# A change to a kernel

A Trainium2 kernel in raw Bass. Each change is traced through the code before it is run; then its result is given, and at the end why.

## The inputs

From the reference program:

~~~python
D_MODEL = 1024
BATCH = 1
SEQ = 256
DEPTH = 2
CHUNK = 64
N_EVEN = (DEPTH + 1) // 2
N_ODD = DEPTH // 2
EPS = 1e-6
ATT_HEADS = 8
ATT_HEAD_DIM = 64
ATT_WIDTH = ATT_HEADS * ATT_HEAD_DIM
ATT_LEFT_CHUNKS = 8
ATT_BAND = (ATT_LEFT_CHUNKS + 1) * CHUNK
ATT_MAX_REL = 128
POOL_WINDOWS = (2, 4, 8, 16)
POOL_GROUPS = 4
POOL_GROUP_DIM = 128
POOL_WIDTH = POOL_GROUPS * POOL_GROUP_DIM
SGU_BLOCK = 128
SGU_GROUPS = 4
SGU_GROUP_DIM = 128
SGU_WIDTH = SGU_GROUPS * SGU_GROUP_DIM
SB_HEADS = 8
SB_HEAD_DIM = 64
SB_WIDTH = SB_HEADS * SB_HEAD_DIM
SB_QBLOCK = 128
EVEN_IN = 3 * ATT_WIDTH + POOL_WIDTH
EVEN_MIX = ATT_WIDTH + POOL_WIDTH
ODD_IN = 2 * SGU_WIDTH + 3 * SB_WIDTH
ODD_MIX = SGU_WIDTH + SB_WIDTH
N_GROUPS = 4
N_EXP_PER_GROUP = 8
TOP_K = 2
EXPERT_FF = 256
kernel_name = "hybrid_chunk_stream_hmoe"
_drawn_inputs = setup_inputs
def setup_inputs(seed: int = 0) -> dict:
    key = jax.random.key(seed)
    ks = jax.random.split(key, 24)
    f32 = jnp.float32
    def nrm(k, shape, scale):
        return jax.random.normal(k, shape, f32) * scale
    def gain(k, shape):
        return 1.0 + 0.1 * jax.random.normal(k, shape, f32)
    G, E, F = N_GROUPS, N_EXP_PER_GROUP, EXPERT_FF
    return {
        "x": jax.random.normal(ks[0], (BATCH, SEQ, D_MODEL), f32),
        "mix_norm_even": gain(ks[1], (N_EVEN, D_MODEL)),
        "w_in_even": nrm(ks[2], (N_EVEN, D_MODEL, EVEN_IN), D_MODEL ** -0.5),
        "att_q_norm": gain(ks[3], (N_EVEN, ATT_HEAD_DIM)),
        "att_k_norm": gain(ks[4], (N_EVEN, ATT_HEAD_DIM)),
        "att_rel_bias": nrm(ks[5], (N_EVEN, ATT_HEADS, 2 * ATT_MAX_REL + 1), 0.5),
        "pool_w": nrm(ks[6], (N_EVEN, POOL_GROUPS, POOL_GROUP_DIM, POOL_GROUP_DIM), POOL_GROUP_DIM ** -0.5),
        "pool_scale": gain(ks[7], (N_EVEN, POOL_WIDTH)),
        "w_out_even": nrm(ks[8], (N_EVEN, EVEN_MIX, D_MODEL), EVEN_MIX ** -0.5),
        "mix_norm_odd": gain(ks[9], (N_ODD, D_MODEL)),
        "w_in_odd": nrm(ks[10], (N_ODD, D_MODEL, ODD_IN), D_MODEL ** -0.5),
        "sgu_v_norm": gain(ks[11], (N_ODD, SGU_WIDTH)),
        "sgu_w": nrm(ks[12], (N_ODD, SGU_GROUPS, SGU_BLOCK, SGU_BLOCK), SGU_BLOCK ** -0.5),
        "sgu_b": gain(ks[13], (N_ODD, SGU_GROUPS, SGU_BLOCK)),
        "w_out_odd": nrm(ks[14], (N_ODD, ODD_MIX, D_MODEL), ODD_MIX ** -0.5),
        "ffn_norm": gain(ks[15], (DEPTH, D_MODEL)),
        "w_router_group": nrm(ks[16], (DEPTH, D_MODEL, G), D_MODEL ** -0.5),
        "w_router_expert": nrm(ks[17], (DEPTH, D_MODEL, G * E), D_MODEL ** -0.5),
        "w_exp_gate": nrm(ks[18], (DEPTH, G, E, D_MODEL, F), D_MODEL ** -0.5),
        "w_exp_up": nrm(ks[19], (DEPTH, G, E, D_MODEL, F), D_MODEL ** -0.5),
        "w_exp_down": nrm(ks[20], (DEPTH, G, E, F, D_MODEL), F ** -0.5),
    }
def setup_inputs(seed=0):
    import zlib
    import numpy as np
    out = dict(_drawn_inputs(seed))
    spreads = {}
    factors = {}
    for name, (base, spread) in spreads.items():
        noise = np.random.default_rng([zlib.crc32(name.encode()), seed]).standard_normal(out[name].shape)
        drawn = base * np.exp(spread * noise) if base else spread * noise
        out[name] = __import__('jax').numpy.asarray(drawn.astype(out[name].dtype))
    for name, factor in factors.items():
        out[name] = (out[name] * factor).astype(out[name].dtype)
    return out
~~~

## The kernel

This version passes the check below. Parts that the changes do not touch are left out, as marked.

~~~python
from collections import namedtuple
import itertools
from contextlib import ExitStack
import concourse.bass as bass
from concourse import mybir
import numpy as np
F32 = mybir.dt.float32
F32R = mybir.dt.float32r
I32 = mybir.dt.int32
U32 = mybir.dt.uint32
ALU = mybir.AluOpType
ACT = mybir.ActivationFunctionType
AX = mybir.AxisListType
P = 128
S = 256
T = S // P
D = 1024
KD = D // P
HEADS, DH = 8, 64
PAIRS = HEADS // 2
W4 = 512
EPS = 1e-6
WINDOWS = (2, 4, 8, 16)
GROUPS, EXPERTS, FF = 4, 8, 256
NEG = -1e30
CH = 2048
RAW = 16
SPLIT = 2
HALF_CH = CH // 2
EVEN_BLOCKS = ("q", "k", "p", "v")
ODD_BLOCKS = ("q", "k", "vv", "u", "v")
EVEN_OUT = ((1, 1), (1, 0), (0, 0), (0, 1))
ODD_OUT = ((0, 1), (0, 0), (1, 0), (1, 1))
EACH = 4
SLOTS = P // EACH
ALL = GROUPS * EXPERTS
QUADS = ALL // EACH
GU_CHUNKS, DOWN_CHUNKS = KD, 4
PER_QUAD = GU_CHUNKS + DOWN_CHUNKS
QUARTER = D // DOWN_CHUNKS
QUARTERS_ADDED = {b: b + 1 for b in range(DOWN_CHUNKS)}
MOE_CHUNKS = QUADS * PER_QUAD
# ... lines 43 to 47 left out
CHUNKS = MOE1 + MOE_CHUNKS
MOE_C0 = (MOE0, MOE1)
def is_moe(c):
    return MOE0 <= c < PROJ1 or c >= MOE1
def mixer_no(c):
    return c if c < MOE0 else c - MOE_CHUNKS
def moe_no(c):
    return c - MOE0 if c < PROJ1 else c - MOE1 + MOE_CHUNKS
PLACES = RAW + 9
TILES_IN = 7
SPILL_AT = QUADS - 1
FREE_AFTER = ((OUT0 + 1.1, OUT0 + 1.1, OUT0 + 0.3, OUT0 - 0.5, OUT0 - 0.5, OUT0 + 2.1, OUT0 + 3.1),
              (OUT1 - 0.9, OUT1 + 1.1, OUT1 + 1.1, OUT1 + 0.5, OUT1 + 0.5, OUT1 + 2.1, OUT1 + 3.1))
def places():
    found, free, inside = [], [-1] * PLACES, [[] for _ in range(PLACES)]
    for c in range(CHUNKS):
# ... lines 64 to 69 left out
        place = min(open_to, key=lambda p: (free[p], p))
        before = inside[place][-1] if inside[place] and free[place] == inside[place][-1] else None
        found.append((place, len(inside[place]), before))
        inside[place].append(c)
        free[place] = c
    return found
PLACE = places()
BEHIND = min(c for c in range(CHUNKS) if MOE0 + SPILL_AT * PER_QUAD <= (PLACE[c][2] or 0) < PROJ1)
C_ID, C_NTRI, C_NONE, C_LT, C_IOTA, C_EPS, C_REV = 0, 128, 256, 384, 512, 545, 546
C_GAIN = 550
C_BOTH = 582
C_N = 618
ROUTER = GROUPS + EXPERTS * GROUPS
TILE = 64
def hybrid_kernel(nc, x_in, x_turned, stream, consts, even_pool, even_bias, even_cols, odd_sgu, odd_vgain,
                  routers, out):
    ctx = ExitStack()
    with ctx:
        def sem(name):
            return ctx.enter_context(nc.semaphore(name))
        def sems(tag, *names):
            return namedtuple(tag, names)(*[sem(f"{tag}_{n}") for n in names])
        base = -(-nc.sbuf_base // 32) * 32
        taken = [base]
        def fixed(name, shape, dt=F32):
            t = nc.alloc_sbuf_tensor_at(name, shape, dt, offset=taken[0])
            taken[0] += -(-4 * int(np.prod(shape[1:])) // 32) * 32
            return t
# ... lines 98 to 107 left out
        def at(name, shape, kib, dt=F32):
            return nc.alloc_sbuf_tensor_at(name, shape, dt, offset=arena + int(kib * 1024))
        late = [at(f"late{n}", [P, CH], kib) for n, kib in enumerate(range(10, 82, 8))]
        whi = at("whi", [P, SPLIT, CH], 50, F32R)
        ident = cst[:, C_ID:C_ID + P]
        negtri = cst[:, C_NTRI:C_NTRI + P]
        negones = cst[:, C_NONE:C_NONE + P]
        before = cst[:, C_LT:C_LT + P]
        iota0, iota1 = cst[:, C_IOTA:C_IOTA + ALL], cst[:, C_IOTA + 1:C_IOTA + 1 + SLOTS]
        eps = cst[:, C_EPS:C_EPS + 1]
        both_tiles = cst[:, C_BOTH:C_BOTH + GROUPS + ALL]
        falling = cst[:, C_REV:C_REV + GROUPS]
        psum = ctx.enter_context(nc.psum_tensor("psum", [P, 8, W4], F32))
        def bank(b, n=W4):
            return psum[:, b, 0:n]
        landed = [sem(f"landed{i}") for i in range(PLACES)]
        first_landed = sem("first_landed")
        hi_done, lo_done, w_used = sem("hi_done"), sem("lo_done"), sem("w_used")
        x_landed, cst_landed, out_written = sem("x_landed"), sem("cst_landed"), sem("out_written")
        moe_used = sem("moe_used")
        def chunk(c):
            place = PLACE[c][0]
            return raw[place][:] if place < RAW else late[place - RAW][:]
        def chunk_landed(eng, c):
            place, n, _ = PLACE[c]
            eng.wait_ge(landed[place], 16 * (n + 1))
        def load_chunk(sp, c):
            place, _, before_it = PLACE[c]
            if before_it is None:
                if place >= RAW:
                    late_free(sp, int(c >= PROJ1), place - RAW)
            elif is_moe(before_it):
                sp.wait_ge(moe_used, EACH * (moe_no(before_it) + 1))
            else:
                sp.wait_ge(w_used, 2 * mixer_no(before_it) + 2)
            sp.dma_start(chunk(c), stream[c]).then_inc(landed[place], 16)
        def late_free(sp, layer, n):
            out = mixer_no((OUT0, OUT1)[layer])
            if n in (3, 4):
                if layer == 0:
                    sp.wait_ge(ev.probs_turned, 6)
                else:
                    sp.wait_ge(od.av_done, 4)
            elif n == 2 and layer == 0:
# ... lines 152 to 158 left out
        def halves_of(c, part):
            n = mixer_no(c)
            return n, slice(part * HALF_CH, (part + 1) * HALF_CH)
        def split_hi(act, c, parts=(0, 1)):
            for part in parts:
                n, cols = halves_of(c, part)
                if c == 0 and part == 0:
                    act.wait_ge(first_landed, 16)
                else:
                    chunk_landed(act, c)
                if n >= SPLIT:
                    act.wait_ge(w_used, 2 * (n - SPLIT) + part + 1)
                nc.scalar.copy(whi[:, n % SPLIT, cols], chunk(c)[:, cols]).then_inc(hi_done, 1)
        def split_lo(dve, c, parts=(0, 1)):
            for part in parts:
                n, cols = halves_of(c, part)
                dve.wait_ge(hi_done, 2 * n + part + 1)
                nc.vector.tensor_tensor(raw_lo[PLACE[c][0]][:, cols], chunk(c)[:, cols],
                                        whi[:, n % SPLIT, cols].bitcast(F32), ALU.subtract).then_inc(lo_done, 1)
        def split_ready(pe, c, part):
            pe.wait_ge(lo_done, 2 * mixer_no(c) + part + 1)
        def three(out_ap, hi, lo, c, cols, first, last):
            w_hi, w_lo = whi[:, mixer_no(c) % SPLIT, cols], raw_lo[PLACE[c][0]][:, cols]
            nc.tensor.matmul(out_ap, hi, w_hi, start=first, stop=False)
            nc.tensor.matmul(out_ap, lo, w_hi, start=False, stop=False)
            return nc.tensor.matmul(out_ap, hi, w_lo, start=False, stop=last)
        dve_chain, dve_count = sem("dve_chain"), [0]
        def link(ins):
            dve_count[0] += 1
            ins.then_inc(dve_chain, 1)
            nc.vector.wait_ge(dve_chain, dve_count[0])
        zeros_ready = sem("zeros_ready")
        def keep_warm_pe(n):
            for _ in range(n):
                nc.tensor.matmul(bank(3), zeros[:], zeros[:].unsqueeze(1).to_broadcast([P, 4, P]), start=True, stop=True, skip_group_check=True)
        ssq, ss, rms, rstd = stat[:, 0:4], stat[:, 4:6], stat[:, 6:8], stat[:, 160:162]
        squared = [at("squared", [P, W4], 20)[:], bank(1)]
        norm = sems("norm", "ssq_ready", "ss_ready", "rms_ready", "rstd_ready", "turned", "hi_ready",
                    "lo_ready")
        def cols_of(nb):
            return slice(nb * W4, (nb + 1) * W4)
        def square_act(act, ph, nb, h_sem, h_before, tiles=range(T)):
            for t in tiles:
                n = 2 * nb + t
                if ph == 0:
                    act.wait_ge(h_sem, h_before + 16)
                else:
                    act.wait_ge(h_sem, h_before + (2 * nb + 2 if ph == 2 else max(n, 1) + 1))
                if ph or n:
                    act.wait_ge(norm.ssq_ready, 4 * ph + n)
                nc.scalar.activation(squared[ph % 2], h[:, t, cols_of(nb)], ACT.Square, accum_out=ssq[:, n:n + 1]
                                     ).then_inc(norm.ssq_ready, 1)
        def rms_act(act, ph):
            act.wait_ge(norm.ss_ready, ph + 1)
            if ph == 0:
                act.wait_ge(cst_landed, 16)
            nc.scalar.activation(rms, ss, ACT.Sqrt, bias=eps, scale=1.0 / D).then_inc(norm.rms_ready, 1)
        def ss_dve(dve, ph):
            dve.wait_ge(norm.ssq_ready, 4 * (ph + 1))
            nc.vector.tensor_tensor(ss, ssq[:, 0:2], ssq[:, 2:4], ALU.add).then_inc(norm.ss_ready, 1)
        def rstd_dve(dve, ph):
            if ph % 2 == 0:
                ss_dve(dve, ph)
            dve.wait_ge(norm.rms_ready, ph + 1)
            nc.vector.reciprocal(rstd, rms).then_inc(norm.rstd_ready, 1)
        def turn_pe(pe, h_sem, h_counts, banks=range(4)):
            for b in banks:
                if b in h_counts:
                    pe.wait_ge(h_sem, h_counts[b])
                for j in range(2):
                    for t in range(T):
                        k = 2 * b + j
                        mm = nc.tensor.transpose(psum[:, 4 + b, j * S + t * P:j * S + (t + 1) * P],
                                                 h[:, t, k * P:(k + 1) * P], ident)
                mm.then_inc(norm.turned, 1)
        def gain_col(ph, k):
            n = C_GAIN + KD * ph + k
            return cst[:, n:n + 1]
        xT = at("xT", [P, KD, S], 24)
        xT_landed = [sem("xT_landed0"), sem("xT_landed1")]
        def turned_part(ph, k):
            return xT[:, k, :] if ph == 0 else psum[:, 4 + k // 2, k % 2 * S:(k % 2 + 1) * S]
        def turned_hi(act, ph, hi, banks=range(4)):
            for b in banks:
                if ph == 0:
                    act.wait_ge(xT_landed[b // 2], 16)
                    act.wait_ge(cst_landed, 16)
                else:
                    act.wait_ge(norm.turned, 4 * (ph - 1) + b + 1)
                for k in (2 * b, 2 * b + 1):
                    ins = nc.scalar.activation(hi[:, k, :], turned_part(ph, k), ACT.Copy, scale=gain_col(ph, k))
                ins.then_inc(norm.hi_ready, 1)
        def turned_lo(dve, ph, hi, lo, banks=range(4)):
            for b in banks:
                dve.wait_ge(norm.hi_ready, 4 * (ph // 2) + b + 1)
                for k in (2 * b, 2 * b + 1):
                    ins = nc.vector.scalar_tensor_tensor(lo[:, k, :], turned_part(ph, k), gain_col(ph, k),
                                                         hi[:, k, :].bitcast(F32), ALU.mult, ALU.subtract)
                ins.then_inc(norm.lo_ready, 1)
        proj_out = [sem("proj_out0"), sem("proj_out1")]
        def project(pe, ph, layer, hi, lo, c0, nb, halves=(0, 1), parts=(0, 1)):
            for kh in halves:
# ... lines 261 to 263 left out
                for part in parts:
# ... lines 265 to 267 left out
                    for kk in (2 * part, 2 * part + 1):
                        k = 4 * kh + kk
                        for t in range(T):
                            mm = three(bank(2 * (nb % 2) + t), hi[:, k, t * P:(t + 1) * P],
                                       lo[:, k, t * P:(t + 1) * P], c, slice(kk * W4, (kk + 1) * W4),
                                       k == 0, k == KD - 1)
                    mm.then_inc(w_used, 1)
        def block_out(act, layer, c0, nb, dst, func=ACT.Copy):
            act.wait_ge(w_used, 2 * (mixer_no(c0) + 2 * nb + 2))
            if nb == 0:
                act.wait_ge(norm.rstd_ready, 2 * layer + 1)
            for t in range(T):
                nc.scalar.activation(dst[:, t, :], bank(2 * (nb % 2) + t), func, scale=rstd[:, t:t + 1]
                                     ).then_inc(proj_out[layer], 1)
# ... lines 282 to 296 left out
        def residual(dve, layer, c0, nb):
            for t in range(T):
                if nb == 1 and t == 0:
                    dve.wait_ge(first_tile_out, layer + 1)
                else:
                    dve.wait_ge(w_used, 2 * (mixer_no(c0) + nb + 3))
                cols = slice(nb * W4, (nb + 1) * W4)
                nc.vector.tensor_tensor(h[:, t, cols], bank(2 * nb + t), h[:, t, cols], ALU.add
                                        ).then_inc(res_added[layer], 1)
# ... lines 306 to 324 left out
        def even_pool_loads(pool):
            pool.dma_start(cols0, even_cols).then_inc(ev.cols_landed, 16)
            pool.wait_ge(norm.ssq_ready, 4)
            pool.dma_start(pb[0][:], even_bias[:, 0:HEADS * P].rearrange("p (j k) -> p j k", j=HEADS)
                           ).then_inc(ev.bias_landed, 16)
            pool.dma_start(pb[1][:], even_bias[:, HEADS * P:].rearrange("p (j k) -> p j k", j=HEADS)
                           ).then_inc(ev.bias_landed, 16)
            pool.wait_ge(ev.bias_landed, 32)
            nc.gpsimd.memset(pb[0][0:64, :, 64:128], NEG).then_inc(ev.bias_masked, 1)
            nc.gpsimd.memset(pb[1][0:64, :, 192:256], NEG).then_inc(ev.bias_masked, 1)
            pool.wait_ge(ev.qk_turned, 4)
            pool.dma_start(pool_c[:], even_pool).then_inc(ev.pool_c_landed, 16)
        def pool_band_pe(pe):
            pe.wait_ge(ev.pool_c_landed, 16)
            pe.wait_ge(ev.biased, 6)
            for g in range(4):
                dst = psum[:, 6 + g // 2, (g % 2) * S:(g % 2 + 1) * S]
                nc.tensor.matmul(dst, p_in[:, 0, g * P:(g + 1) * P], pool_c[:, g, 0:256],
                                 start=True, stop=False, skip_group_check=True)
                mm = nc.tensor.matmul(dst[:, P:S], p_in[:, 1, g * P:(g + 1) * P], pool_c[:, g, 256:384],
                                      start=False, stop=True, skip_group_check=True)
                if g % 2:
                    mm.then_inc(ev.banded, 1)
        def pool_weight_pe(pe):
            for g in range(4):
                if g % 2 == 0:
                    pe.wait_ge(ev.pooled_ready, g // 2 + 1)
                mm = nc.tensor.matmul(psum[:, 6 + g // 2, (g % 2) * S:(g % 2 + 1) * S],
                                      pool_c[:, g, 384:512], pooled[:, g, :], start=True, stop=True,
                                      skip_group_check=True)
                if g % 2:
                    mm.then_inc(ev.pool_done, 1)
        def heads(ap):
            return ap.rearrange("p (h d) -> p h d", d=DH)
        def head_squares(dve, src, i, out_count):
            dve.wait_ge(proj_out[0], out_count)
            squares = psum[:, 4 + 2 * i:6 + 2 * i, :]
            link(nc.vector.tensor_tensor(squares, src[:], src[:], ALU.mult))
            nc.vector.tensor_reduce(hss[:, 16 * i:16 * i + 16], squares.rearrange("p t (h d) -> p (t h) d", d=DH),
                                    AX.X, ALU.add).then_inc(ev.ss_ready, 1)
        def head_rms(act, i):
            act.wait_ge(ev.ss_ready, i + 1)
            nc.scalar.activation(hrms[:, 16 * i:16 * i + 16], hss[:, 16 * i:16 * i + 16], ACT.Sqrt, bias=eps,
                                 scale=1.0 / DH).then_inc(ev.rms_ready, 1)
        def head_norm(dve, src, i):
            dve.wait_ge(ev.rms_ready, i + 1)
            r = hrs[:, 16 * i:16 * i + 16]
            link(nc.vector.reciprocal(r, hrms[:, 16 * i:16 * i + 16]))
            view = src[:].rearrange("p t (h d) -> p (t h) d", d=DH)
            nc.vector.tensor_tensor(view, view, r.unsqueeze(2).to_broadcast([P, 16, DH]), ALU.mult
                                    ).then_inc(ev.qk_ready, 1)
        def turn_pairs(pe, src, b0, signal):
            for t in range(T):
                for j in range(PAIRS):
                    mm = nc.tensor.transpose(psum[:, b0 + t, j * P:(j + 1) * P], src[:, t, j * P:(j + 1) * P], ident)
                mm.then_inc(signal, 1)
        def pairs_view(b):
            return bank(b).rearrange("p (j s) -> p j s", j=PAIRS)
        SCORES = ((4, 5), (6, 7, 0, 1))
        SCORED = ((0, 1), (0, 2, 1, 3))
        def scores_pe(pe, t):
            n = (t + 1) * P
            per = W4 // n
            for i in range(PAIRS):
                for par in range(2):
                    rows = slice(64 * par, 64 * par + 64)
                    b = SCORES[t][par if t == 0 else 2 * par + i // per]
                    mm = nc.tensor.matmul(psum[:, b, (i % per) * n:(i % per + 1) * n], qT0[rows, i, t * P:(t + 1) * P],
                                          kT0[rows, i, 0:n], start=True, stop=True, skip_group_check=True)
                    if i % per == per - 1:
                        mm.then_inc(ev.scored, 1)
        def softmax_dve(dve, t):
            n = (t + 1) * P
            per = W4 // n
            for n_done, m in enumerate(SCORED[t]):
                b = SCORES[t][m]
                dve.wait_ge(ev.scored, (0 if t == 0 else 2) + n_done + 1)
                view = pb[t][:, m * per:(m + 1) * per, :]
                nc.vector.tensor_tensor(view, bank(b).rearrange("p (j k) -> p j k", k=n), view, ALU.add
                                        ).then_inc(ev.biased, 1)
            dve.wait_ge(ev.biased, 2 if t == 0 else 6)
            nc.vector.tensor_reduce(nmax[:, 8 * t:8 * t + 8], pb[t][:], AX.X, ALU.max, negate=True
                                    ).then_inc(ev.nmax_ready, 1)
        def softmax_act(act, t):
            act.wait_ge(ev.nmax_ready, t + 1)
            for j in range(HEADS):
                nc.scalar.activation(pb[t][:, j, :], pb[t][:, j, :], ACT.Exp, bias=nmax[:, 8 * t + j:8 * t + j + 1],
                                     accum_out=rsum[:, 8 * t + j:8 * t + j + 1]).then_inc(ev.probs_ready, 1)
        def turn_probs(pe, t):
            for kt in range(t + 1):
                for j in range(HEADS):
                    b = SCORES[t][2 * kt + j // 4]
                    if kt == 0 and j % 4 == 0:
                        pe.wait_ge(ev.shared, 2 * t + j // 4 + 1)
                    mm = nc.tensor.transpose(psum[:, b, (j % 4) * P:(j % 4 + 1) * P],
                                             pb[t][:, j, kt * P:(kt + 1) * P], ident)
                    if j % 4 == 3:
                        mm.then_inc(ev.probs_turned, 1)
        def pt_copy(eng, signal, t, m):
            eng.wait_ge(ev.probs_turned, (0 if t == 0 else 2) + m + 1)
            dst = pt0[:, 4 * m:4 * m + 4, :] if t == 0 else pt1[:, m // 2, 4 * (m % 2):4 * (m % 2) + 4, :]
            copy = nc.scalar.copy if eng is nc.scalar else nc.vector.tensor_copy
            copy(dst, bank(SCORES[t][m]).rearrange("p (j s) -> p j s", j=4)).then_inc(signal, 1)
        def share_dve(dve, t, parts=(0, 1)):
            for m in parts:
                hd = slice(4 * m, 4 * m + 4)
                n = slice(8 * t + 4 * m, 8 * t + 4 * m + 4)
                dve.wait_ge(ev.probs_ready, 8 * t + 4 * m + 4)
                link(nc.vector.reciprocal(rinv[:, n], rsum[:, n]))
                nc.vector.tensor_tensor(pb[t][:, hd, :], pb[t][:, hd, :],
                                        rinv[:, n].unsqueeze(2).to_broadcast([P, 4, (t + 1) * P]), ALU.mult
                                        ).then_inc(ev.shared, 1)
        def pv_pe(pe, t):
            for i in range(PAIRS):
                for kt in range(t + 1):
                    for par in range(2):
                        hd, j = 2 * i + par, 4 * par + i
                        probs = pt0[:, j, :] if t == 0 else pt1[:, kt, j, :]
                        mm = nc.tensor.matmul(psum[64 * par:64 * par + 64, 4 + t, i * P:(i + 1) * P],
                                              v_in[:, kt, hd * DH:(hd + 1) * DH], probs, start=(kt == 0),
                                              stop=(kt == t), skip_group_check=True)
                        if i == PAIRS - 1 and kt == t:
                            mm.then_inc(ev.pv_done, 1)
        def even_pe(pe):
            def even_block(nb, halves=(0, 1)):
                project(pe, 0, 0, hnT_hi0, hnT_lo0, PROJ0, nb, halves)
            pe.wait_ge(zeros_ready, 1)
            keep_warm_pe(12)
            pe.wait_ge(cst_landed, 16)
            pe.wait_ge(first_landed, 16)
            keep_warm_pe(4)
            pe.wait_ge(hi_done, 1)
            keep_warm_pe(6)
            pe.wait_ge(xT_landed[0], 16)
            keep_warm_pe(4)
            pe.wait_ge(norm.hi_ready, 1)
            keep_warm_pe(2)
            even_block(0)
            even_block(1)
            pe.wait_ge(ev.qk_ready, 1)
            turn_pairs(pe, q_in, 4, ev.qk_turned)
            even_block(2)
            pe.wait_ge(ev.qk_ready, 2)
            turn_pairs(pe, k_in, 6, ev.qk_turned)
            even_block(3, (0,))
            pe.wait_ge(ev.qT_ready, 4)
            pe.wait_ge(proj_out[0], 6)
            scores_pe(pe, 0)
            scores_pe(pe, 1)
            even_block(3, (1,))
            pool_band_pe(pe)
            pe.wait_ge(ev.biased, 2)
# ... lines 477 to 488 left out
            pe.wait_ge(ev.pt_dve, 3)
            pv_pe(pe, 1)
            out_step(pe, OUT0, EVEN_OUT, 1, mixP_hi, mixP_lo)
            pe.wait_ge(ev.mixA_lo_ready, 2)
            out_step(pe, OUT0, EVEN_OUT, 2, mixA_hi, mixA_lo)
            out_step(pe, OUT0, EVEN_OUT, 3, mixA_hi, mixA_lo)
        def even_act(act):
            split_hi(act, 0, (0,))
            turned_hi(act, 0, hnT_hi0, (0, 1))
            split_hi(act, 0, (1,))
            turned_hi(act, 0, hnT_hi0, (2, 3))
            split_hi(act, 1)
            square_act(act, 0, 0, x_landed, 0)
            square_act(act, 0, 1, x_landed, 0)
            rms_act(act, 0)
            split_hi(act, 2)
            split_hi(act, 3)
            block_out(act, 0, PROJ0, 0, q_in)
            split_hi(act, 4, (0,))
            head_rms(act, 0)
            split_hi(act, 4, (1,))
            split_hi(act, 5)
            block_out(act, 0, PROJ0, 1, k_in)
            split_hi(act, 6, (0,))
            head_rms(act, 1)
            split_hi(act, 6, (1,))
            split_hi(act, 7)
            block_out(act, 0, PROJ0, 2, p_in)
            split_hi(act, OUT0)
            softmax_act(act, 0)
            block_out(act, 0, PROJ0, 3, v_in)
# ... lines 520 to 522 left out
            for b in range(2):
                act.wait_ge(ev.pool_done, b + 1)
                for g in (2 * b, 2 * b + 1):
                    nc.scalar.activation(mixP_hi[:, g, :], psum[:, 6 + b, (g % 2) * S:(g % 2 + 1) * S],
                                         ACT.Copy, scale=cols0[:, 2 + g:3 + g]).then_inc(ev.mixP_hi_ready, 1)
            split_hi(act, OUT0 + 1)
            pt_copy(act, ev.pt_act, 1, 0)
            pt_copy(act, ev.pt_act, 1, 2)
            split_hi(act, OUT0 + 2)
            for t in range(T):
                act.wait_ge(ev.pv_done, 2 * t + 2)
                nc.scalar.copy(mixA_hi[:, :, t * P:(t + 1) * P], pairs_view(4 + t)).then_inc(ev.mixA_hi_ready, 1)
            split_hi(act, OUT0 + 3)
            square_act(act, 1, 0, res_added[0], 0)
        def even_dve(dve):
            split_lo(dve, 0, (0,))
            turned_lo(dve, 0, hnT_hi0, hnT_lo0, (0, 1))
            split_lo(dve, 0, (1,))
            turned_lo(dve, 0, hnT_hi0, hnT_lo0, (2, 3))
            split_lo(dve, 1)
            rstd_dve(dve, 0)
            split_lo(dve, 2)
            split_lo(dve, 3)
            head_squares(dve, q_in, 0, 2)
            split_lo(dve, 4, (0,))
            head_norm(dve, q_in, 0)
            split_lo(dve, 4, (1,))
            split_lo(dve, 5)
            dve.wait_ge(ev.cols_landed, 16)
            for t in range(T):
                dve.wait_ge(ev.qk_turned, t + 1)
                nc.vector.tensor_scalar(qT0[:, :, t * P:(t + 1) * P], pairs_view(4 + t), cols0[:, 0:1],
                                        DH ** -0.5, ALU.mult, ALU.mult).then_inc(ev.qT_ready, 1)
# ... lines 556 to 570 left out
            for b in range(2):
                dve.wait_ge(ev.banded, b + 1)
                nc.vector.tensor_copy(pooled[:, 2 * b:2 * b + 2, :], bank(6 + b).rearrange("p (j s) -> p j s", j=2)
                                      ).then_inc(ev.pooled_ready, 1)
            pt_copy(dve, ev.pt_dve, 0, 1)
# ... lines 576 to 603 left out
        HALF = 4 * S + 4 * P
# ... lines 605 to 616 left out
        def odd_pool_loads(pool):
            pool.wait_ge(moe_used, EACH * (PER_QUAD * SPILL_AT + 1))
            pool.dma_start(sgu[:], odd_sgu).then_inc(od.sgu_landed, 16)
            pool.wait_ge(norm.lo_ready, 5)
            pool.dma_start(vgain[:], odd_vgain.partition_broadcast(P)).then_inc(od.vgain_landed, 16)
            pool.wait_ge(od.sgu_landed, 16)
            view = sgu[:, 0:4 * P].rearrange("p (g t) -> p g t", g=4)
            nc.gpsimd.affine_select(out=view, in_=view, pattern=[[0, 4], [1, P]], compare_op=ALU.is_ge, fill=0.0,
                                    base=0, channel_multiplier=-1).then_inc(od.tril_ready, 1)
        def gating_pe(pe):
            pe.wait_ge(od.tril_ready, 1)
            pe.wait_ge(proj_out[1], 8)
            pe.wait_ge(od.vn_ready, T)
            for g in range(4):
                mm = nc.tensor.matmul(psum[:, 2 + g // 2, g % 2 * S:(g % 2 + 1) * S].rearrange("p (n t) -> p n t", n=T),
                                      sgu[:, g * P:(g + 1) * P], vv_in[:, :, g * P:(g + 1) * P], start=True, stop=True,
                                      skip_group_check=True)
                if g % 2:
                    mm.then_inc(od.gated, 1)
        z_banks = psum[:, 4:8, :].rearrange("p (h b) n -> p h (b n)", h=2)[:, :, 0:HALF // 2]
        def half_parts(view):
            return (view[:, :, 0:2 * S].rearrange("p h (i s) -> p h i s", i=2),
                    view[:, :, 2 * S:HALF // 2].rearrange("p h (i s) -> p h i s", i=2))
# ... lines 640 to 687 left out
            def odd_block(nb, halves=(0, 1), parts=(0, 1)):
                project(pe, 2, 1, hnT_hi1, hnT_lo1, PROJ1, nb, halves, parts)
# ... lines 690 to 723 left out
        def stick_act(act, group, amid=lambda: None):
            soft = stick[group]
            if group == 0:
                nc.scalar.preload_act_table_set("natural_log_exp_and_others")
            act.wait_ge(od.z_done, group + 1)
            nc.scalar.activation(soft[:], z_banks, ACT.Abs).then_inc(od.abs_ready, 1)
            amid()
            act.wait_ge(od.abs_ready, group + 1)
            nc.scalar.activation(soft[:], soft[:], ACT.Exp, scale=-1.0).then_inc(od.exp_ready, 1)
            act.wait_ge(od.exp_ready, group + 1)
            nc.scalar.activation(soft[:], soft[:], ACT.Ln, bias=1.0).then_inc(od.ln_ready, 1)
        def stick_dve(dve, group):
            dve.wait_ge(od.ln_ready, group + 1)
            nc.vector.scalar_tensor_tensor(stick[group][:], z_banks, 0.0, stick[group][:], ALU.max, ALU.add
                                           ).then_inc(od.rest_ready, 1)
        def stick_hi_act(act, group):
            act.wait_ge(od.rest_ready, group + 1)
            if group == 1:
                act.wait_ge(w_used, 2 * mixer_no(OUT1))
            nc.scalar.copy(stick_hi[group][:], stick[group][:]).then_inc(od.stick_hi_ready, 1)
        def stick_lo_dve(dve, group):
            dve.wait_ge(od.stick_hi_ready, group + 1)
            nc.vector.tensor_tensor(stick_lo[group][:], stick[group][:], stick_hi[group][:].bitcast(F32), ALU.subtract
                                    ).then_inc(od.stick_lo_ready, 1)
        def weights_act(act, group):
            if group == 0:
                nc.scalar.preload_act_table_set("natural_log_exp_and_others")
            act.wait_ge(od.sum_done, group + 1)
            nc.scalar.activation(stick[group][:], z_banks, ACT.Exp).then_inc(od.stick_ready, 1)
        def mixD_act(act, group):
            act.wait_ge(od.av_done, 2 * group + 2)
            nc.scalar.copy(mixD_hi[:, 2 * group:2 * group + 2, :], bank(7 - group).rearrange("p (j s) -> p j s", j=2)
                           ).then_inc(od.mixD_hi_ready, 1)
        def mixD_dve(dve, group):
            dve.wait_ge(od.mixD_hi_ready, group + 1)
            nc.vector.tensor_tensor(mixD_lo[:, 2 * group:2 * group + 2, :],
                                    bank(7 - group).rearrange("p (j s) -> p j s", j=2),
                                    mixD_hi[:, 2 * group:2 * group + 2, :].bitcast(F32), ALU.subtract
                                    ).then_inc(od.mixD_lo_ready, 1)
# ... lines 763 to 804 left out
        def odd_dve(dve):
# ... lines 806 to 814 left out
            rstd_dve(dve, 2)
            nc.vector.tensor_scalar(bigid[:], ident, -NEG, None, ALU.mult).then_inc(od.big_ready, 1)
            nc.vector.tensor_copy(tri[:], negtri).then_inc(od.big_ready, 1)
            nc.vector.tensor_copy(ones[:], negones).then_inc(od.big_ready, 1)
# ... lines 819 to 874 left out
        LOGITS = GROUPS + ALL
        r_small = at("r_small", [P, 480], 4)
        top_idx = at("top_idx", [P, T, 8], 4 + 1.875, U32)
        def rs(a, n):
            return r_small[:, a:a + n]
        def by_tile(a, n):
            return rs(a, T * n).rearrange("p (t n) -> p t n", t=T)
# ... lines 882 to 891 left out
        def both(ap):
            return ap.rearrange("p t j -> p (t j)")
        def of_tile(ap):
            return ap.rearrange("p (t j) e -> p t j e", t=T)
# ... lines 896 to 901 left out
        def moe_pool_loads(pool, layer):
            if layer == 0:
                pool.wait_ge(ev.pv_done, 4)
            else:
                pool.wait_ge(od.av_done, 4)
            pool.dma_start(rw[:], routers[layer]).then_inc(m.rw_landed, 16)
        def route_pe(pe, layer):
            turn_pe(pe, res_added[layer], {0: 2}, (0, 1))
# ... lines 910 to 939 left out
        def route_act(act, layer):
# ... lines 941 to 950 left out
            for t in range(T):
                nc.scalar.activation(gexp[:, 4 * t:4 * t + 4], logits[:, t, 0:4], ACT.Exp, bias=ngmax[:, t:t + 1],
                                     scale=rstd[:, t:t + 1], accum_out=gsum[:, t:t + 1]).then_inc(m.gsum_ready, 1)
            act.wait_ge(m.ediff_ready, layer + 1)
            nc.scalar.activation(eexp, ediff, ACT.Exp).then_inc(m.eexp_ready, 1)
# ... lines 956 to 1013 left out
        def no(layer, q):
            return QUADS * layer + q
        def by_expert(ap):
            return ap.rearrange("p t (e s) -> p t e s", e=EACH)
        def of_quad(ap, q):
            return ap[:, :, EACH * q:EACH * q + EACH].unsqueeze(3).to_broadcast([P, T, EACH, SLOTS])
        def pick_dve(dve, layer, q):
            if no(layer, q):
                dve.wait_ge(m.pickT_turned, no(layer, q))
            if q == 0:
                for t in range(T):
                    ins = nc.vector.tensor_tensor(by_expert(pick[:])[:, t], iota1.unsqueeze(1).to_broadcast([P, EACH, SLOTS]),
                                                  of_quad(slot1, q)[:, t], ALU.is_equal)
                    ins.then_inc(m.pick_ready if t else m.pick_begun, 1)
                return
            nc.vector.tensor_tensor(by_expert(pick[:]),
                                    iota1.unsqueeze(1).unsqueeze(1).to_broadcast([P, T, EACH, SLOTS]),
                                    of_quad(slot1, q), ALU.is_equal).then_inc(m.pick_ready, 1)
        def pickw_dve(dve, layer, q):
            dve.wait_ge(m.pick_ready, no(layer, q) + 1)
            dve.wait_ge(m.rows_scaled, no(layer, q) + 1)
            nc.vector.tensor_tensor(by_expert(pick[:]), by_expert(pick[:]), of_quad(comb, q), ALU.mult
                                    ).then_inc(m.pickw_ready, 1)
        GATHER = ((2, range(0, 4)), (3, range(4, 8)))
        GATHER_FIRST = ((3, range(0, 1)), (5, range(1, 2)), (6, range(2, 4)), (7, range(4, 6)), (4, range(6, 8)))
        def gathers(layer, q):
            first = len(GATHER_FIRST)
            return layer * (first + 2 * (QUADS - 1)) + (0 if q == 0 else first + 2 * (q - 1))
        def gather_parts(q):
            return GATHER if q else GATHER_FIRST
# ... lines 1044 to 1058 left out
        def x_dve(dve, layer, q):
            if no(layer, q):
                dve.wait_ge(moe_used, EACH * (PER_QUAD * (no(layer, q) - 1) + GU_CHUNKS))
            for part, (b, ks) in enumerate(gather_parts(q)):
                dve.wait_ge(m.gathered, gathers(layer, q) + part + 1)
                n = C_GAIN + KD * (2 * layer + 1) + ks[0]
                nc.vector.tensor_tensor(x[:, ks[0]:ks[0] + len(ks), :],
                                        bank(b, len(ks) * P).rearrange("p (k s) -> p k s", k=len(ks)),
                                        cst[:, n:n + len(ks)].unsqueeze(2).to_broadcast([P, len(ks), P]), ALU.mult
                                        ).then_inc(m.x_ready, 1)
        def four_pe(pe, b, lhs, c, start, stop):
            for e in range(EACH):
                rows = slice(SLOTS * e, SLOTS * (e + 1))
                nc.tensor.matmul(psum[rows, b, :], lhs[:, rows], chunk(c)[:, e * W4:(e + 1) * W4], start=start,
                                 stop=stop).then_inc(moe_used, 1)
        def gate_up_pe(pe, layer, q, k):
            c = MOE_C0[layer] + PER_QUAD * q + k
            for part, (_, ks) in enumerate(gather_parts(q)):
                if k == ks[0]:
                    pe.wait_ge(m.x_ready, gathers(layer, q) + part + 1)
            if k == 0 and no(layer, q):
                pe.wait_ge(m.hid_ready, no(layer, q))
            chunk_landed(pe, c)
            four_pe(pe, 0, x[:, k, :], c, k == 0, k == KD - 1)
# ... lines 1083 to 1098 left out
        def turn_pick_pe(pe, layer, q):
            pe.wait_ge(m.pickw_ready, no(layer, q) + 1)
            pe.wait_ge(m.rowscale_ready, no(layer, q) + 1)
            for t in range(T):
                mm = nc.tensor.transpose(psum[:, 1, t * P:(t + 1) * P], pick[:, t, :], ident)
            mm.then_inc(m.pickT_turned, 1)
        def turn_hid_pe(pe, layer, q):
            pe.wait_ge(m.hid_ready, no(layer, q) + 1)
            pe.wait_ge(m.pickT_ready, no(layer, q) + 1)
            for j in range(2):
                mm = nc.tensor.transpose(psum[:, 1, S + j * P:S + (j + 1) * P], hid[:, j * P:(j + 1) * P], ident)
            mm.then_inc(m.hid_turned, 1)
        def scatter_pe(pe, layer, q, i):
            pe.wait_ge(m.pickT_ready, no(layer, q) + 1)
            pe.wait_ge(m.y_ready, DOWN_CHUNKS * no(layer, q) + i + 1)
            if q == 0:
                pe.wait_ge(m.x_ready, gathers(layer, 1))
            for t in range(T):
                nc.tensor.matmul(psum[:, 4 + i, t * QUARTER:(t + 1) * QUARTER], pickT[:, t * P:(t + 1) * P], y[:, i % 2, :],
                                 start=(q == 0 and t == 0), stop=(q == QUADS - 1), skip_group_check=True
                                 ).then_inc(m.scattered, 1)
        def row_scale_pe(pe, layer, q):
            pe.wait_ge(m.pick_ready, no(layer, q) + 1)
            if q == 0:
                pe.wait_ge(m.spill_ready, layer + 1)
            if no(layer, q):
                pe.wait_ge(m.pickT_ready, no(layer, q))
                pe.wait_ge(m.hidT_ready, no(layer, q))
            for t in range(T):
                mm = nc.tensor.matmul(psum[:, 1, 0:1], pick[:, t, :], rstd[:, t:t + 1], start=(t == 0), stop=(t == 1),
                                      skip_group_check=True)
            mm.then_inc(m.rows_scaled, 1)
# ... lines 1131 to 1165 left out
        def pickT_act(act, layer, q):
            act.wait_ge(m.pickT_turned, no(layer, q) + 1)
            if no(layer, q):
                act.wait_ge(m.scattered, 2 * DOWN_CHUNKS * no(layer, q))
            nc.scalar.copy(pickT[:], psum[:, 1, 0:S]).then_inc(m.pickT_ready, 1)
        def experts_act(act, layer):
            for q in range(QUADS):
# ... lines 1173 to 1193 left out
                for i in range(DOWN_CHUNKS):
                    act.wait_ge(moe_used, EACH * (c + GU_CHUNKS + i + 1))
                    if i >= 2:
                        act.wait_ge(m.scattered, 2 * DOWN_CHUNKS * no(layer, q) + 2 * (i - 1))
                    nc.scalar.copy(y[:, i % 2, :], bank(2 + i % 2, QUARTER)).then_inc(m.y_ready, 1)
                    if (layer, q, i) == (0, QUADS - 1, 2):
                        turned_hi(act, 2, hnT_hi1, (0,))
        def h_dve(dve, layer, parts=range(4)):
            for i in parts:
                dve.wait_ge(m.scattered, 2 * DOWN_CHUNKS * no(layer, QUADS - 1) + 2 * i + 2)
                quarter = h[:, :, i * QUARTER:(i + 1) * QUARTER]
                nc.vector.tensor_tensor(quarter, bank(4 + i).rearrange("p (t n) -> p t n", t=T), quarter, ALU.add
                                        ).then_inc(m.h_added, 1)
# ... lines 1207 to 1223 left out
        def spill_flag(eng, layer):
            eng.wait_ge(m.spill_ready, layer + 1)
            return eng.value_load(spill[0:1, layer:layer + 1], min_val=0, max_val=1)
# ... lines 1227 to 1282 left out
        def spill_act(act, layer):
            flag = spill_flag(act, layer)
            spl = spill_sems[layer]
            with act.If(flag > 0):
# ... lines 1287 to 1292 left out
                for n in range(ALL):
# ... lines 1294 to 1300 left out
                    if n:
                        act.wait_ge(spl.y_done, n)
                    nc.scalar.copy(hidT2[:], bank(1).rearrange("p (t j s) -> p t j s", t=T, j=2)
                                   ).then_inc(spl.hidT_ready, 1)
            with act.Else():
# ... lines 1306 to 1316 left out
                                                       gate2[:, t, :], ALU.mult, ALU.mult).then_inc(spl.hid_ready, 1)
            with dve.Else():
                pass
        block = ctx.enter_context(nc.Block())
        @block.sync
        def _(sp):
            sp.dma_start(cst[:], consts).then_inc(cst_landed, 16)
            sp.dma_start(chunk(0)[:, 0:HALF_CH], stream[0, :, 0:HALF_CH]).then_inc(first_landed, 16)
            sp.dma_start(xT[:, 0:4, :], x_turned[:, 0:4, :]).then_inc(xT_landed[0], 16)
            sp.dma_start(chunk(0)[:, HALF_CH:CH], stream[0, :, HALF_CH:CH]).then_inc(landed[0], 16)
            sp.dma_start(xT[:, 4:8, :], x_turned[:, 4:8, :]).then_inc(xT_landed[1], 16)
            load_chunk(sp, 1)
            sp.dma_start(h[:], x_in.rearrange("a (t p) d -> p (a t) d", p=P)).then_inc(x_landed, 16)
            for c in range(2, CHUNKS):
                if c == RAW + 3:
                    sp.wait_ge(ev.pool_c_landed, 16)
                if c == BEHIND:
                    spill_sp(sp, 0)
                load_chunk(sp, c)
            spill_sp(sp, 1)
            out_tiles = out.rearrange("a (t p) d -> p (a t) d", p=P)
            for i in range(DOWN_CHUNKS):
                sp.wait_ge(m.h_added, DOWN_CHUNKS + i + 1)
                cols = slice(i * QUARTER, (i + 1) * QUARTER)
                sp.dma_start(out_tiles[:, :, cols], h[:, :, cols]).then_inc(out_written, 16)
            sp.wait_ge(out_written, 16 * DOWN_CHUNKS)
        @block.gpsimd
        def _(pool):
            nc.gpsimd.memset(zeros[:].bitcast(F32), 0.0).then_inc(zeros_ready, 1)
            even_pool_loads(pool)
            moe_pool_loads(pool, 0)
            odd_pool_loads(pool)
            moe_pool_loads(pool, 1)
        @block.tensor
        def _(pe):
            even_pe(pe)
            for layer in range(2):
                if layer:
                    odd_pe(pe)
                route_pe(pe, layer)
                experts_pe(pe, layer)
        @block.scalar
        def _(act):
            even_act(act)
            for layer in range(2):
                if layer:
                    odd_act(act)
                route_act(act, layer)
                experts_act(act, layer)
        @block.vector
        def _(dve):
            even_dve(dve)
            for layer in range(2):
                if layer:
                    odd_dve(dve)
                route_dve(dve, layer)
                experts_dve(dve, layer)
def shape_constants():
    r = np.arange(P)
    c = np.zeros((P, C_N), np.float32)
    c[:, C_ID:C_ID + P] = np.eye(P)
    c[:, C_NTRI:C_NTRI + P] = -(r[:, None] >= r[None, :]).astype(np.float32)
    c[:, C_NONE:C_NONE + P] = -1
    c[:, C_LT:C_LT + P] = r[:, None] < r[None, :]
    c[:, C_IOTA:C_IOTA + 1 + SLOTS] = np.arange(1 + SLOTS)
    c[:, C_EPS] = EPS
    c[:, C_REV:C_REV + GROUPS] = (GROUPS - np.arange(GROUPS)) * 2.0 ** 100
    return c
def band_constants():
    s, t = np.arange(S)[:, None], np.arange(S)[None, :]
    full = np.stack([((s <= t) & (s > t - w)) / np.minimum(t + 1, w) - (s == t) for w in WINDOWS], 1)
    full = full.astype(np.float32)
    return full[:P], full[P:, :, P:]
_INS = ["x", "x_turned", "stream", "consts", "even_pool", "even_bias", "even_cols", "odd_sgu", "odd_vgain", "routers"]
def laid_out(a):
    def tiles(w):
        n = w.shape[1] // W4
        return w.reshape(2, 4, P, n, W4).transpose(3, 0, 2, 1, 4).reshape(n, 2, P, CH)
    stream = np.empty((CHUNKS, P, CH), np.float32)
    def mixer(c0, w_in, order, names, w_out, out_order):
        t = tiles(w_in)
        for nb, name in enumerate(order):
            stream[c0 + 2 * nb:c0 + 2 * nb + 2] = t[names.index(name)]
        t = tiles(w_out)
        for i, (half, nb) in enumerate(out_order):
            stream[c0 + 2 * len(order) + i] = t[nb, half]
    mixer(PROJ0, a["w_in_even"][0], EVEN_BLOCKS, ("q", "k", "v", "p"), a["w_out_even"][0], EVEN_OUT)
    mixer(PROJ1, a["w_in_odd"][0], ODD_BLOCKS, ("u", "vv", "q", "k", "v"), a["w_out_odd"][0], ODD_OUT)
    for layer, c0 in enumerate((MOE0, MOE1)):
        moe = stream[c0:c0 + MOE_CHUNKS].reshape(QUADS, PER_QUAD, P, EACH, W4)
        up = moe[:, :GU_CHUNKS].reshape(QUADS, GU_CHUNKS, P, EACH, 2, FF)
        for n, name in enumerate(("w_exp_gate", "w_exp_up")):
            src = a[name][layer].reshape(QUADS, EACH, KD, P, FF)
            up[:, :, :, :, n, :] = src.transpose(0, 2, 3, 1, 4)
        src = a["w_exp_down"][layer].reshape(QUADS, EACH, 2, P, DOWN_CHUNKS, QUARTER)
        moe[:, GU_CHUNKS:] = src.transpose(0, 4, 3, 1, 2, 5).reshape(QUADS, DOWN_CHUNKS, P, EACH, W4)
    order = [0, 2, 4, 6, 1, 3, 5, 7]
    q, k = np.arange(S)[:, None], np.arange(S)[None, :]
    bias = a["att_rel_bias"][0][:, np.clip(q - k, -128, 128) + 128][order]
    even_bias = np.concatenate([bias[:, :P, :P].transpose(1, 0, 2).reshape(P, -1),
                                bias[:, P:, :].transpose(1, 0, 2).reshape(P, -1)], 1)
    band0, band1 = band_constants()
    return {
        "x": a["x"],
        "x_turned": a["x"][0].T.reshape(KD, P, S).transpose(1, 0, 2),
        "stream": stream,
        "consts": np.concatenate([shape_constants()[:, :C_GAIN]] + [
            a[name][i].reshape(KD, P).T for name, i in
            (("mix_norm_even", 0), ("ffn_norm", 0), ("mix_norm_odd", 0), ("ffn_norm", 1))] + [
            np.tile(np.eye(TILE, GROUPS + ALL, dtype=np.float32), (2, 1))], 1),
        "even_pool": np.concatenate([band0, band1, a["pool_w"][0].transpose(1, 0, 2)], 2),
        "even_bias": even_bias,
        "even_cols": np.concatenate([np.tile(a["att_q_norm"][0], 2)[:, None], np.tile(a["att_k_norm"][0], 2)[:, None],
                                     a["pool_scale"][0].reshape(4, P).T], 1),
        "odd_sgu": np.concatenate([a["sgu_w"][0].transpose(2, 0, 1).reshape(P, 4 * P), a["sgu_b"][0].T], 1),
        "odd_vgain": a["sgu_v_norm"][0],
        "routers": np.concatenate([a["w_router_group"], a["w_router_expert"]], 2).reshape(2, KD, P, ROUTER).transpose(
            0, 2, 1, 3).reshape(2, P, KD * ROUTER),
    }
def kernel(**inputs):
# ... lines 1437 to 1441 left out
    for name in _INS:
        arrays[name] = np.ascontiguousarray(data[name])
        args.append(nc.dram_tensor(name, arrays[name].shape, F32, kind="ExternalInput").ap())
    out = nc.dram_tensor("out", (1, S, D), F32, kind="ExternalOutput").ap()
    hybrid_kernel(nc, *args, out)
    r = _run(nc, [arrays], core_ids=[0])
    return r.results[0]["out"]
~~~

## The check

Each version is built for the chip and then run in the instruction-level simulator with its race detector on. The run must end, and the outputs must be finite and agree with the reference within bounds. A version can fail by a data race, a semaphore race, a deadlock, NaN or inf, wrong values, a read of memory that it has not written, or a refusal by the build. The simulator fills memory that was never written with NaN and refuses most reads of bytes that still belong to an earlier tile.

## Change 1, to the kernel above

~~~diff
--- before.py
+++ after.py
@@ -81,7 +81,7 @@
 C_N = 618
 ROUTER = GROUPS + EXPERTS * GROUPS
 TILE = 64
-def hybrid_kernel(nc, x_in, x_turned, stream, consts, even_pool, even_bias, even_cols, odd_sgu, odd_vgain,
+def hybrid_kernel(nc, x_turned, stream, consts, even_pool, even_bias, even_cols, odd_sgu, odd_vgain,
                   routers, out):
     ctx = ExitStack()
     with ctx:
@@ -123,7 +123,7 @@
         landed = [sem(f"landed{i}") for i in range(PLACES)]
         first_landed = sem("first_landed")
         hi_done, lo_done, w_used = sem("hi_done"), sem("lo_done"), sem("w_used")
-        x_landed, cst_landed, out_written = sem("x_landed"), sem("cst_landed"), sem("out_written")
+        cst_landed, out_written = sem("cst_landed"), sem("out_written")
         moe_used = sem("moe_used")
         def chunk(c):
             place = PLACE[c][0]
@@ -201,12 +201,12 @@
             for t in tiles:
                 n = 2 * nb + t
                 if ph == 0:
-                    act.wait_ge(h_sem, h_before + 16)
+                    act.wait_ge(h_sem, h_before + n + 1)
                 else:
                     act.wait_ge(h_sem, h_before + (2 * nb + 2 if ph == 2 else max(n, 1) + 1))
                 if ph or n:
                     act.wait_ge(norm.ssq_ready, 4 * ph + n)
-                nc.scalar.activation(squared[ph % 2], h[:, t, cols_of(nb)], ACT.Square, accum_out=ssq[:, n:n + 1]
+                nc.scalar.activation(squared[ph % 2], bank(4 + n) if ph == 0 else h[:, t, cols_of(nb)], ACT.Square, accum_out=ssq[:, n:n + 1]
                                      ).then_inc(norm.ssq_ready, 1)
         def rms_act(act, ph):
             act.wait_ge(norm.ss_ready, ph + 1)
@@ -236,6 +236,20 @@
             return cst[:, n:n + 1]
         xT = at("xT", [P, KD, S], 24)
         xT_landed = [sem("xT_landed0"), sem("xT_landed1")]
+        x_back = sem("x_back")
+        def turn_back_pe(pe):
+            for nb in range(2):
+                pe.wait_ge(xT_landed[nb], 16)
+                for t in range(T):
+                    for k in range(4):
+                        mm = nc.tensor.transpose(psum[:, 4 + 2 * nb + t, k * P:(k + 1) * P],
+                                                 xT[:, 4 * nb + k, t * P:(t + 1) * P], ident)
+                    mm.then_inc(x_back, 1)
+        def x_back_dve(dve):
+            for nb in range(2):
+                for t in range(T):
+                    dve.wait_ge(x_back, 2 * nb + t + 1)
+                    nc.vector.tensor_copy(h[:, t, cols_of(nb)], bank(4 + 2 * nb + t))
         def turned_part(ph, k):
             return xT[:, k, :] if ph == 0 else psum[:, 4 + k // 2, k % 2 * S:(k % 2 + 1) * S]
         def turned_hi(act, ph, hi, banks=range(4)):
@@ -459,7 +473,9 @@
             keep_warm_pe(4)
             pe.wait_ge(norm.hi_ready, 1)
             keep_warm_pe(2)
-            even_block(0)
+            even_block(0, (0,))
+            turn_back_pe(pe)
+            even_block(0, (1,))
             even_block(1)
             pe.wait_ge(ev.qk_ready, 1)
             turn_pairs(pe, q_in, 4, ev.qk_turned)
@@ -498,8 +514,8 @@
             split_hi(act, 0, (1,))
             turned_hi(act, 0, hnT_hi0, (2, 3))
             split_hi(act, 1)
-            square_act(act, 0, 0, x_landed, 0)
-            square_act(act, 0, 1, x_landed, 0)
+            square_act(act, 0, 0, x_back, 0)
+            square_act(act, 0, 1, x_back, 0)
             rms_act(act, 0)
             split_hi(act, 2)
             split_hi(act, 3)
@@ -540,6 +556,7 @@
             split_lo(dve, 0, (1,))
             turned_lo(dve, 0, hnT_hi0, hnT_lo0, (2, 3))
             split_lo(dve, 1)
+            x_back_dve(dve)
             rstd_dve(dve, 0)
             split_lo(dve, 2)
             split_lo(dve, 3)
@@ -1326,7 +1343,6 @@
             sp.dma_start(chunk(0)[:, HALF_CH:CH], stream[0, :, HALF_CH:CH]).then_inc(landed[0], 16)
             sp.dma_start(xT[:, 4:8, :], x_turned[:, 4:8, :]).then_inc(xT_landed[1], 16)
             load_chunk(sp, 1)
-            sp.dma_start(h[:], x_in.rearrange("a (t p) d -> p (a t) d", p=P)).then_inc(x_landed, 16)
             for c in range(2, CHUNKS):
                 if c == RAW + 3:
                     sp.wait_ge(ev.pool_c_landed, 16)
@@ -1387,7 +1403,7 @@
     full = np.stack([((s <= t) & (s > t - w)) / np.minimum(t + 1, w) - (s == t) for w in WINDOWS], 1)
     full = full.astype(np.float32)
     return full[:P], full[P:, :, P:]
-_INS = ["x", "x_turned", "stream", "consts", "even_pool", "even_bias", "even_cols", "odd_sgu", "odd_vgain", "routers"]
+_INS = ["x_turned", "stream", "consts", "even_pool", "even_bias", "even_cols", "odd_sgu", "odd_vgain", "routers"]
 def laid_out(a):
     def tiles(w):
         n = w.shape[1] // W4
@@ -1417,7 +1433,6 @@
                                 bias[:, P:, :].transpose(1, 0, 2).reshape(P, -1)], 1)
     band0, band1 = band_constants()
     return {
-        "x": a["x"],
         "x_turned": a["x"][0].T.reshape(KD, P, S).transpose(1, 0, 2),
         "stream": stream,
         "consts": np.concatenate([shape_constants()[:, :C_GAIN]] + [
~~~

### Trace

1. Hunks in the diff's order.
 - Signature: `x_in` dropped.
 - Semaphores: `x_landed` dropped.
 - `square_act`: phase 0 waits `h_before + n + 1` and reads `bank(4 + n)` instead of `h`.
 - New `x_back`, `turn_back_pe` (PE: `xT` to banks 4–7) and `x_back_dve` (DVE: banks 4–7 to `h`).
 - `even_pe`: block 0 is split into halves with `turn_back_pe` between them.
 - `even_act`: both phase-0 square calls take `x_back`.
 - `even_dve`: `x_back_dve` sits between `split_lo(dve, 1)` and `rstd_dve(dve, 0)`.
 - `block.sync`: the load of `h` is removed.
 - `_INS` and `laid_out`: `"x"` removed.

2. Arguments. `args` follows `_INS`, now x_turned, stream, consts, even_pool, even_bias, even_cols, odd_sgu, odd_vgain, routers, and `out` comes last. The signature has the same order. The printed code has no remaining use of `x_in` or `x_landed`; the lines left out of `kernel` and the helpers cannot be checked for one. The semaphore count stays the same, one out and one in.

3. Does the turned-back data equal x? `x_turned` is `.T.reshape(KD, P, S).transpose(1, 0, 2)`, so `xT[p, k, s]` is x[s, 128k+p]. For nb=0, t=0, k=0 the transpose of `xT[:, 0, 0:128]` gives tokens on partitions and features 0–127 in columns 0–127 of bank 4. Middle trip, nb=0, t=1, k=3: `xT[:, 3, 128:256]` goes to bank 5, columns 384–511. Last, nb=1, t=1, k=3: `xT[:, 7, 128:256]` goes to bank 7, features 896–1023. `x_back_dve` copies bank 4+2nb+t to `h[:, t, cols_of(nb)]`, where `cols_of(1)` is 512:1024. The values land where the DMA put them. Each transpose has an fp32 128×128 input and an fp32 output; four fill one 2 KiB bank, none crossing it.

4. Who writes the operands of the transposes first? `xT_landed[0]` covers `xT[:, 0:4, :]` and `xT_landed[1]` covers `xT[:, 4:8, :]`; the loop waits on `xT_landed[nb]` for k = 4nb to 4nb+3. `ident` lies in `cst`, and `even_pe` has already executed `pe.wait_ge(cst_landed, 16)`. Both operands are present.

5. Counts of `x_back`. PE increments once per (nb, t): 1, 2, 3, 4. ACT has n = 2nb+t and waits 1, 2, 3, 4 with `h_before` 0. DVE waits 2nb+t+1, the same values. The bank ACT reads, 4+n, is the bank whose last transpose carries that increment. The Trainium skill's TensorE page says matmuls complete in program order, so one increment on k=3 covers k=0 to 2. The counter has a single producer.

6. Is there a cycle? PE's `even_block(0, (0,))` needs chunk 0 split and turned, which ACT and DVE do before any `x_back` wait. `turn_back_pe` then waits only on DMA. `even_block(0, (1,))` needs chunk 1's `lo_done`; `split_hi(act, 1)` and `split_lo(dve, 1)` also precede the `x_back` waits. ACT then squares, DVE copies and waits `ssq_ready` 4, ACT's `rms_act` waits `ss_ready`, and DVE's reciprocal waits `rms_ready`. `split_hi(act, 2)` needs `w_used` 1 and then 2, both from PE's first half. Lines 261–263 and 265–267 of `project` are left out and not guessed at; block 3 is already called in halves with the same arguments. No cycle appears.

7. Accumulation across the split. Block 0 accumulates in banks 0 and 1, with start at k=0 and stop at k=7. The transposes between its halves write banks 4–7. On the PSUM page a `first_mm` clears only its own bank, so the open sums keep their bits.

8. Reuse of banks 4–7. The next printed writer is `head_squares(dve, q_in, 0, 2)`, writing banks 4–5 on DVE. Before it `ss_dve` waits `norm.ssq_ready` 4, so all four ACT reads are complete. The DVE copies are earlier in the same queue, and `ss_ready` to `rms_ready` passes through ACT and back before the overwrite. PE's `turn_pairs(pe, q_in, 4, …)` waits `qk_ready` 1, later still. The write-after-read question is closed on both engines.

9. Does the longer life of `xT` collide with another buffer? `xT` takes arena 24–32 KiB, while `squared[0]` takes 20–22. Several arena allocations are left out. `block_out` for nb=0 waits `w_used` 4, given by PE after `turn_back_pe`. `pb` loads wait `ssq_ready` 4, which needs `x_back` 4. The bias-side and q_in-side writers are therefore behind the new reads, wherever those buffers sit; an unseen earlier writer cannot be judged.

10. The copies into `h` carry no increment: does `residual` read them safely? They are followed on DVE by the `ss` add, whose `ss_ready` ACT waits on before giving `rms_ready`, on which DVE waits. As the VectorE queue is strict FIFO and a next op not held may overlap, this round trip matters: it stands long before `residual`. PE's next `turn_pe` and ACT's next squares wait `res_added`. Ordered.

11. Operand legality. An ACT Square from PSUM into SBUF with `accum_out`, both [128, 512] fp32, is permitted, as is a DVE copy from PSUM. Neither GpSimd nor DMA touches PSUM. `squared[0]` and `ssq` keep the `ssq_ready` chain between squares.

12. Do ACT and DVE meet in a bank? For n=0 both are released by `x_back` 1 and both only read bank 4; nothing orders them, and the same holds for banks 5 to 7. No bytes are changed by either, so a read/write race does not arise. The PSUM page, however, counts ScalarE and VectorE reads of one bank and quadrant at the same time as a collision on the chip. Whether the simulator's detector reports read against read is not settled by the printed code: the phase-2 pair `turned_hi`/`turned_lo` orders its reads through `hi_ready`. This stays open. PE, meanwhile, writes the following bank, so write against read does not occur.

13. Removed waits. The old 16-count wait guarded only the DMA of `h`; phase 0 no longer reads `h`, and its new source is guarded by `x_back`. The output stores wait `h_added` as before.

14. Weighing. Values, counts, bank reuse and progress all close. The riskiest access is the pair of unordered reads of banks 4–7 by `square_act` and `x_back_dve`. `pe`'s increment on `mm.then_inc(x_back, 1)` orders both after the write, `dve.wait_ge(norm.ssq_ready, 4 * (ph + 1))` orders ACT's squares before the next write, and the round trip from `ss_ready` to `rms_ready` orders the DVE copies before it. A report of a read/read bank conflict is the main way this could fail; a pass is the likelier forecast.

Verdict before the run: it passes the check (chance of passing: 69 in 100).

### Result

The version failed with a data race.

~~~text
PsumBankConflict: PSUM bank conflict (core 0): Activation READ(psum) and the earlier DVE READ(psum) both use PSUM bank 4, partitions 0-31, and nothing orders them: the earlier instruction is DVE instruction #13 and engine Activation is only synchronized with DVE instructions through #6.
Prior Instruction I-8036 : DVE TensorCopy wait:S[x_back]>=1 out=[dt.float32@h_81_set:[[2048, 128], [1, 512]]] in=[dt.float32@psum_set+2048:[[4096, 128], [1, 512]]] 
Current Instruction I-6692 : ACT Activation wait:S[x_back]>=1 out=[dt.float32@squared_96_set:[[512, 128], [1, 512]], dt.float32@stat_83_set:[[176, 128], [1, 1]]] in=[dt.float32@psum_set+2048:[[4096, 128], [1, 512]], 0, 1, 0] func=ActivationFunctionType.Square  update:S[norm_ssq_ready]++1
~~~

## Trying a fix

Step 12 found this: DVE's TensorCopy from bank 4 and ACT's Square both waited only for `x_back` 1, and DVE was known through #6 while the copy is #13. The copy of bank 4+n must wait for `ssq_ready` n+1, which covers all four banks.

~~~diff
--- before.py
+++ after.py
@@ -250,4 +250,5 @@
                 for t in range(T):
                     dve.wait_ge(x_back, 2 * nb + t + 1)
+                    dve.wait_ge(norm.ssq_ready, 2 * nb + t + 1)
                     nc.vector.tensor_copy(h[:, t, cols_of(nb)], bank(4 + 2 * nb + t))
         def turned_part(ph, k):
~~~

The square of bank 4+n raises `ssq_ready` to n+1, so the copy of that bank now follows the square. ACT's four squares wait for PE and for their own count, never for these copies, so no cycle arises; `rms_act` comes after them. Later increments of `ssq_ready` follow the counted ones. The remaining risk is a fault hidden so far, likely a left-out buffer that shares `xT`'s bytes, or a later use of `h`. Chance of passing: 86 in 100.

The patched version passed the check.

The run confirms that one wait per copy orders the readers of banks 4 to 7; the patched version was not run on a chip. It cures the fault and keeps the turn-back. It gives up the overlap of a bank's square with its own copy. "must wait for `ssq_ready` n+1" is too strong: a count raised by each copy, with ACT waiting on it, also orders the pair.

## Why change 1 failed

The rule comes from the message and from the Trainium skill's PSUM page: two engines on one bank and quadrant collide, reads against reads included. A semaphore from the writer orders each reader after the write, not one reader after the other.

A run on a chip can go wrong when the reads overlap: the PSUM page measured ScalarE-read with VectorE-read raising `PSUM_COLLISION` and returning wrong data. This kernel on a chip: not run.

In the passing kernel phase 0 read `h` in SBUF, behind `x_landed`, so no bank was shared.

The trace in hindsight. Step 12 found the pair and the rule, then left it open: "Whether the simulator's detector reports read against read is not settled by the printed code". With the PSUM page's rule on reads, the unordered pair should have weighed for a failure. Step 12 also noted that `turned_hi`/`turned_lo` are ordered through `hi_ready`; `turned_lo` needs that wait for its data too, since it subtracts `hi`, while the new copy had no such dependence on the square. Its sentence that a read/write race does not arise is true but beside the point. Step 14 then called a pass likelier, though no wait ordered the two reads.

Step 10 holds: the copies carry no increment, but DVE's wait on `rms_ready` proves ACT's progress and the `ss` add, and with it the copies, which come earlier in DVE's own order. The message does not report this. In the patched version the copies still carry none, and its run passed.

To carry over. When a change lets a second engine read a PSUM bank that another engine also reads, check for an order between the two readers as well as after the writer: ScalarE and VectorE reads of one bank and quadrant conflict when nothing orders them.
